# A change to a kernel

A Trainium2 kernel in raw Bass. Each change is traced through the code before it is run; then its result is given, and at the end why.

## The inputs

From the reference program:

~~~python
D_MODEL = 1024
BATCH = 1
SEQ = 256
DEPTH = 2
GDN_HEADS = 8
GDN_DK = 128
GDN_DV = 128
GDN_QK = GDN_HEADS * GDN_DK
GDN_WIDTH = GDN_HEADS * GDN_DV
GDN_CONV_CH = 2 * GDN_QK + GDN_WIDTH
CONV_WIDTH = 5
CHUNK = 64
DIFF_HEADS = 8
DIFF_DH = 64
DIFF_DV = 2 * DIFF_DH
DIFF_QK = DIFF_HEADS * 2 * DIFF_DH
DIFF_WIDTH = DIFF_HEADS * DIFF_DV
Q_BLOCK = 128
ROPE_THETA = 500000.0
ROPE_DIM = DIFF_DH // 4
EPS = 1e-6
_SEG = (GDN_QK, GDN_QK, GDN_WIDTH, 4 * GDN_HEADS, GDN_WIDTH,
        DIFF_QK, DIFF_QK, DIFF_WIDTH, DIFF_WIDTH, D_MODEL, D_MODEL)
N_IN = sum(_SEG)
SPLIT_IDX = tuple(sum(_SEG[:i + 1]) for i in range(len(_SEG) - 1))
DEPTH_2 = 1
MIX_WIDTH = D_MODEL
POOL_WIDTH = MIX_WIDTH // 2
POOL_WINDOWS = (2, 4, 8, 16)
N_POOL_GROUPS = len(POOL_WINDOWS)
POOL_GROUP_DIM = POOL_WIDTH // N_POOL_GROUPS
ATTN_WIDTH = MIX_WIDTH - POOL_WIDTH
HEAD_DIM = 64
N_ATTN_HEADS = ATTN_WIDTH // HEAD_DIM
DILATED_BRANCHES = ((128, 1), (512, 4), (2048, 16))
ATTN_BLOCK = 128
def setup_inputs(seed=0):
    out = dict(first_inputs(seed))
    for name, value in second_inputs(seed + 1).items():
        if name != "x":
            out[name + "_2"] = value
    return out
def setup_inputs(seed=0):
    import zlib
    import numpy as np
    out = dict(_drawn_inputs(seed))
    spreads = {}
    factors = {'diff_subln_w': 3.834,
     'b_router_2': 2.678,
     'b_gate_up_2': 8.0,
     'b_down_2': 8.0,
     'g_ple_2': 7.592}
    for name, (base, spread) in spreads.items():
        noise = np.random.default_rng([zlib.crc32(name.encode()), seed]).standard_normal(out[name].shape)
        drawn = base * np.exp(spread * noise) if base else spread * noise
        out[name] = __import__('jax').numpy.asarray(drawn.astype(out[name].dtype))
    for name, factor in factors.items():
        out[name] = (out[name] * factor).astype(out[name].dtype)
    return out
~~~

## The kernel

This version passes the check below. Parts that the changes do not touch are left out, as marked.

~~~python
import math
from contextlib import ExitStack
import numpy as np
import concourse.bass as bass
from concourse import mybir
F32 = mybir.dt.float32
I32 = mybir.dt.int32
ALU = mybir.AluOpType
ACT = mybir.ActivationFunctionType
AXX = mybir.AxisListType.X
P = 128
S = 256
NT = S // P
D = 1024
KC = D // P
DEPTH = 2
H = 8
PAIRS = 4
NB = 512
CH = 3 * D
CB = CH // P
TAPS = 5
PAD = TAPS // 2
AB = 3 * D
Z_A = AB + 4 * H
Q_B = Z_A + D
Z_B = Q_B + 3 * D
GATES = Z_B + D
BASE = 16
LOW, TOP = 4, 3
EPS = 1e-6
NE = 32
TOPK = 4
CAP = 64
ROUNDS = S // CAP
SLOTS = 6
RING = 5
LAYER_SLOTS = 3
ROPE_HALF = 8
NEG = -1e30
DIFF_SCALE = 64 ** -0.5
C_ID, C_TRI, C_STRICT, C_IOTA, C_LVL = 0, 128, 384, 512, 640
C_M16 = C_LVL + TOP * 2 * P
C_BLK = C_M16 + 2 * P
C_ID16 = C_BLK + P
# ... lines 46 to 51 stand in the diff
    j = np.arange(P)[:, None]
    i = np.arange(P)[None, :]
    c = np.zeros((P, C_N), np.float32)
    c[:, C_ID:C_ID + P] = j == i
    c[:, C_TRI:C_TRI + P] = j <= i
    c[:, C_TRI + P:C_TRI + 2 * P] = j >= i
    c[:, C_STRICT:C_STRICT + P] = j < i
    c[:, C_IOTA:C_IOTA + P] = i % CAP
    for n in range(TOP):
        s = 1 << (LOW + n)
        m = ((j // s) % 2 == 0) & ((i // s) % 2 == 1) & (i // (2 * s) == j // (2 * s))
        c[:, C_LVL + (2 * n) * P:C_LVL + (2 * n + 1) * P] = m
        c[:, C_LVL + (2 * n + 1) * P:C_LVL + (2 * n + 2) * P] = m.T
    same = i // BASE == j // BASE
    c[:, C_M16:C_M16 + P] = same & (j < i)
    c[:, C_M16 + P:C_M16 + 2 * P] = same & (j > i)
    c[:, C_BLK:C_BLK + P] = same
    c[:, C_ID16:C_ID16 + BASE] = j % BASE == np.arange(BASE)[None, :]
    inv = np.float64(500000.0) ** (-(np.arange(0, 2 * ROPE_HALF, 2) / (2.0 * ROPE_HALF)))
    c[:, C_MISC:C_MISC + ROPE_HALF] = inv.astype(np.float32)
    for l in range(DEPTH):
        lam = 0.8 - 0.6 * math.exp(-0.3 * l)
        c[:, C_MISC + 8 + l] = lam
        c[:, C_MISC + 10 + l] = 1.0 - lam
    band = np.zeros((S, 4, S), np.float32)
    for g, w in enumerate((2, 4, 8, 16)):
        for t in range(S):
            band[max(0, t - w + 1):t + 1, g, t] = np.float32(1.0) / np.float32(min(t + 1, w))
            band[t, g, t] -= 1.0
    q = np.arange(S)[:, None]
    k = np.arange(S)[None, :]
    d = q - k
    count = ((d >= 0) & (d <= 128)).astype(np.float32) + ((d >= 0) & (d % 4 == 0)) + ((d >= 0) & (d % 16 == 0))
    oh = np.zeros((33, 512), np.float32)
    for m in range(512):
        dist = 255 - m
        if dist < 0 or (dist > 128 and dist % 4):
            oh[32, m] = NEG
            continue
        b = dist if dist < 16 else min(31, 16 + int(math.log(dist / 16) / math.log(2048 / 16) * 16))
        oh[b, m] = 1.0
    return {"c_main": c, "c_band": band.reshape(S, 4 * S), "c_count": count.astype(np.float32), "c_bucket": oh}
def block_kernel(nc, a, out):
    ctx = ExitStack()
    with ctx:
        def sb(name, shape, dt=F32):
            return ctx.enter_context(nc.sbuf_tensor(name, shape, dt))
        sems = {}
        def s(name):
            if name not in sems:
                sems[name] = ctx.enter_context(nc.semaphore(name))
            return sems[name]
        ONCE = {
            "pe_once": ("vec_ps", "pool_ps", "pmix_ps", "boutT_ps", "logits_ps", "rank_ps", "gatesT_ps", "pT_ps"),
            "act_once": ("sincos", "vec_sb", "lam_exp", "pooled", "pmixed", "boutT", "gate_exp", "gatesT", "pT_sb"),
            "dve_once": ("ones_set", "angles", "lam_sums", "mix_gain", "top_neg", "mask_sb", "gates_sb"),
        }
        def once(signal):
            return next(s(name) for name, signals in ONCE.items() if signal in signals)
        def await_once(eng, signal):
            for name, signals in ONCE.items():
                if signal in signals:
                    eng.wait_ge(s(name), signals.index(signal) + 1)
# ... lines 115 to 179 left out
        region = sb("region", [P, 19552 + KC * NB])
# ... lines 181 to 281 left out
        for pos in range(26):
            slot = pos % LAYER_SLOTS
# ... lines 284 to 287 left out
        LOADED = [DEPTH * n + 1 for n in PER_LAYER]
        def tile_src(l, pos):
            if pos < 6:
                c = pos * NB
            elif pos < 12:
                c = Q_B + (pos - 6) * NB
            elif pos < 16:
                c = (Z_A if pos < 14 else Z_B) + (pos % 2) * NB
            elif pos < 24:
                g, kind = divmod(pos - 16, 4)
                if kind >= 2:
                    return a["w_pa" if kind == 2 else "w_pb"][l, :, g * NB:(g + 1) * NB]
                c = GATES + kind * D + g * NB
            else:
                return a["w_out"][l, :, (pos - 24) * NB:(pos - 23) * NB]
            return a["w_in"][l, :, c:c + NB]
        def tile_read(l, pos):
            if pos < 6:
                return "qkv_ps", l * 12 + 2 * (pos + 1)
            if pos < 12:
                return "seg_ps", l * 12 + 2 * (pos - 5)
            if pos < 16:
                return "z_ps", l * 8 + 2 * (pos - 11)
            if pos < 24:
                return "merge_ps1", l * 8 + pos - 15
            return "xo_ps", l * 4 + pos - 21
        lay = "(k p) n -> p k n"
        NCONST = 8 + DEPTH * 7 + 2
        @block.sync
        def _(sp):
            def load(dst, src, name, **kw):
                sp.dma_start(dst, src, **kw).then_inc(s(name), 16)
            load(c_main[:, :], a["c_main"], "const_in")
            load(x[:, :, :], a["x"][0].rearrange("(t p) c -> p t c", p=P), "const_in")
            load(wk(0)[V_NORM:V_MIX, 0:P], a["norm_w"].rearrange("l (k p) -> (l k) p", p=P), "const_in")
            for row, name in ((V_MIX, "g_mix_2"), (V_FFN, "g_ffn_2"), (V_PLE, "g_ple_2"), (V_FIN, "final_norm_w")):
                src = a[name] if name != "final_norm_w" else a[name].rearrange("(l n) -> l n", l=1)
                load(wk(0)[row:row + 8, 0:P], src.rearrange("l (k p) -> (l k) p", p=P), "const_in")
            load(wk(0)[V_POOL:V_N, 0:P], a["pool_scale_2"].rearrange("l (k p) -> (l k) p", p=P), "const_in")
            for l in range(DEPTH):
                load(wk(0)[0:TAPS * CB, (1 + l) * P:(2 + l) * P], a["conv_w"][l].rearrange("w (b p) -> (w b) p", p=P), "const_in")
                load(wab[:, l * 256:(l + 1) * 256].rearrange("p (k n) -> p k n", k=KC),
                     a["w_in"][l, :, AB:AB + 4 * H].rearrange(lay, p=P), "const_in")
                for off, n, src in ((R_GDN, P, a["gdn_norm_w"][l:l + 1, :]), (R_SUB, P, a["diff_subln_w"][l:l + 1, :]),
                                    (R_ALOG, 16, a["a_log"][l:l + 1].rearrange("o d h -> o (d h)")),
                                    (R_DT, 16, a["dt_bias"][l:l + 1].rearrange("o d h -> o (d h)")),
                                    (R_LAM, 256, a["diff_lambda"][l:l + 1].rearrange("o d h -> o (d h)"))):
                    load(rows[:, l * R_N + off:l * R_N + off + n], src.broadcast_to([P, n]), "const_in")
            load(rel[0:32, :], a["rel_bias_2"], "const_in")
            load(pos_i[:, :], a["positions"][0].rearrange("(t p) -> p t", p=P), "const_in", allow_slow_non_contiguous=True)
            read = {}
            load(bucket, a["c_bucket"], "bucket_in")
            def load_tile(dst, src, slot, reader):
                if slot in read:
                    sp.wait_ge(s(read[slot][0]), read[slot][1])
                load(dst, src, f"w_in_slot{slot}")
                read[slot] = reader
            for l in range(DEPTH):
# ... lines 346 to 352 stand in the diff
                        for rows_of, dst, name in ((0, E_all, "g_rows_in"), (4 * H, LT_all, "b_rows_in")):
                            load(dst.rearrange("p h u c -> p (h u c)"),
                                 rows_scratch[rows_of:rows_of + 4 * H, :].rearrange("(o r) c -> o (r c)", o=1).broadcast_to([P, 4 * H * P]), name)
                    if l == 0 and pos == 6:
                        sp.wait_ge(s("bias_rows"), H)
                        for h0, h1 in ((0, 5), (5, H)):
                            load(scratch[h0:h1].rearrange("h p n -> p h n"),
                                 wk(bias_at[h0], h1 - h0).rearrange("p (h n) -> p h n", n=NB), "bias_stored")
            sp.wait_ge(s("z_gated"), 8 * DEPTH)
            load(grow_l, a["final_norm_w"].rearrange("(o n) -> o n", o=1).broadcast_to([P, D]), "fnorm_in")
            for n in range(4):
                load_tile(slot_w(MIX_SLOTS[n]), a["w_in_2"][0, :, n * NB:(n + 1) * NB].rearrange(lay, p=P), MIX_SLOTS[n],
                          ("z2_ps", 2 * (n + 1)))
            read[5] = ("x_added", 4 * DEPTH)
            for n in range(2):
                load_tile(slot_w(MIX_SLOTS[4 + n]), a["w_out_2"][0, :, n * NB:(n + 1) * NB].rearrange(lay, p=P),
                          MIX_SLOTS[4 + n], ("xm_ps", n + 3))
            sp.wait_ge(s("x_added"), 4 * DEPTH)
            load(band, a["c_band"].rearrange("(t p) (g c) -> p t g c", p=P, g=4), "mix_in")
            load(count.rearrange("p (t c) -> p t c", t=NT), a["c_count"].rearrange("(t p) c -> p t c", p=P), "mix_in")
            load(wpool, a["w_pool_2"][0].rearrange("g p c -> p g c"), "mix_in")
            sp.wait_ge(s("bias_stored"), 32)
            sp.wait_ge(s("x_final"), NT)
            for t in range(NT):
                src = bass.AP(scratch.tensor, 255 - t * P, [[NB - 1, P], [P * NB, H], [1, S]])
                load(bias2.rearrange("p (h t k) -> p h t k", h=H, t=NT)[:, :, t, :], src, "mix_in")
            def bias_rows_in(row):
                for g in range(2):
                    load(bpad[32 * g:32 * g + 1, :], row[:, g * D:(g + 1) * D], "bias_in")
            def expert(e, i, slots=range(6)):
                for j in slots:
                    if i is None and j in read:
                        sp.wait_ge(s(read[j][0]), read[j][1])
                    if j < 4:
                        src = gate_up_src[ds(e * D + j * 256, 256), :].rearrange("(p k) n -> p (k n)", k=2)
                    else:
                        src = down_src[ds(e * D + (j - 4) * 512, 512), :].rearrange("(p k) n -> p (k n)", k=4)
                    if i is not None:
                        sp.wait_ge(s({3: "gate_up_ps", 5: "y_ps"}.get(j, f"w_used{j}")), i)
                    load(slot_mem(j), src, f"w_in_slot{j}")
                    if i is not None and j == 3:
                        bias_rows_in(bgu[ds(e, 1), :])
            gate_up_src = a["w_gate_up_2"][0].rearrange("e d n -> (e d) n")
            down_src = a["w_down_2"][0].rearrange("e d n -> (e d) n")
            bgu = a["b_gate_up_2"][0]
            expert(0, None, (1, 2, 3, 4))
            await_once(sp, "pooled")
            load(grow, a["g_ffn_2"].broadcast_to([P, D]), "g_ffn_in")
            sp.wait_ge(s("x_mixed"), 4)
            load(wr, a["w_router_2"][0].rearrange("(k p) e -> p k e", p=P), "ffn_in")
            load(brow, a["b_router_2"].broadcast_to([P, NE]), "ffn_in")
            load(b_down[0:NE, :], a["b_down_2"][0], "ffn_in")
            expert(0, None, (0, 5))
            load(ptok, a["p_2"][0, 0].rearrange("(t p) c -> p t c", p=P), "ple_in")
            load(grow_l, a["g_final_2"].rearrange("(o n) -> o n", o=1).broadcast_to([P, D]), "ple_in")
            bias_rows_in(bgu[0:1, :])
            sp.wait_ge(s("rounds_known"), 1)
            rounds = sp.value_load(rounds_i[0:1, 0:1], min_val=1, max_val=ROUNDS)
# ... lines 411 to 424 left out
        def _(pe):
            def w_wait(l, pos):
                slot, k = LAYER_TILES[pos]
# ... lines 428 to 454 left out
            for l in range(DEPTH):
                hb = l * H
                transpose16(blk(x), 4 * l, ("x_added", 4 * l - 2, 2) if l > 0 else None, 4)
                for t in range(NT):
                    mm = product(pb[6][:, t * 32:(t + 1) * 32], lambda k: hT[:, k, t * P:(t + 1) * P],
                                 lambda k: wab[:, l * 256 + k * 32:l * 256 + (k + 1) * 32])
                mm.then_inc(s("ab_ps"), 1)
                for u in range(12):
                    if u % 2 == 0:
                        w = w_wait(l, u // 2)
                    if u >= 4:
                        pe.wait_ge(s("qkv_sb"), l * 12 + u - 3)
                    for b in range(2):
                        c = (2 * (u % 2) + b) * P
                        mm = product(pb[u % 4][:, b * S:(b + 1) * S], lambda k: w[:, k, c:c + P], lambda k: hT[:, k, :])
                    mm.then_inc(s("qkv_ps"), 1)
                    if u == 0:
                        pe.wait_ge(s("rr_in"), NT * (l + 1))
                        for t in range(NT):
                            mm = pe.matmul(pb[4][:, t * P:(t + 1) * P], rr_in[:, t, :], ident, start=True, stop=True)
                        mm.then_inc(s("rr_ps"), 1)
                    elif l == 0 and u in (6, 7):
                        pe.wait_ge(s("bucket_in"), 16)
                        for h in range(4 * (u - 6), 4 * (u - 5)):
                            if h >= 2:
                                pe.wait_ge(s("bias_rows"), h - 1)
                            pe.matmul(pb[(4, 7)[h % 2]][:, :], rel[:, h:h + 1].broadcast_to([33, P]), bucket,
                                      start=True, stop=True).then_inc(s("bias_ps"), 1)
                    if u == 1:
                        pe.wait_ge(s("g_sb"), l + 1)
                        for d in range(2):
                            g_d = ab[:, 2 + d, :, :].rearrange("p t h -> p (t h)")
                            pe.matmul(pb[5][:, d * 16:(d + 1) * 16], tri[:, d, :], g_d, start=True, stop=True)
                            mm = pe.matmul(pb[5][:, 32 + d * 16:32 + (d + 1) * 16], ones[:, :], g_d, start=True, stop=True)
                        mm.then_inc(s("gcum_ps"), 1)
                    elif u == 4:
                        pe.wait_ge(s("gp_sb"), l + 1)
                        pe.transpose(pb[5][0:64, P:2 * P], gp, ident).then_inc(s("gpT_ps"), 1)
                def norm_sums(i):
                    pe.wait_ge(s("qk_sq"), l * 8 + i + 1)
                    if i >= 2:
                        pe.wait_ge(s("qk_ln"), l * 8 + i - 1)
                    pe.matmul(pb[6 + i % 2][:, :], ones[:, :], qk_sq[i % 2], start=True, stop=True).then_inc(s("qk_norm_ps"), 1)
                def gram(n):
                    pe.wait_ge(s("qk_unit"), l * 8 + 2 * (n // 2) + 2)
                    if n >= 2:
                        pe.wait_ge(s("gd_kkd"), hb + n - 1)
                    for t in range(NT):
                        kt, qt = head_rows(1, n, t), head_rows(0, n, t)
                        pe.matmul(pb[4 + n % 2][:, t * P:(t + 1) * P], kt, kt, start=True, stop=True)
                        mm = pe.matmul(pb[4 + n % 2][:, (2 + t) * P:(3 + t) * P], kt, qt, start=True, stop=True)
                    mm.then_inc(s("gd_kk_ps"), 1)
                for u in range(12):
                    t = u % 2
                    if t == 0:
                        w = w_wait(l, 6 + u // 2)
                    if u >= 4:
                        pe.wait_ge(s("seg_sb"), l * 12 + u - 3)
                    else:
# ... lines 514 to 525 stand in the diff
                        w_wait(l, 12 + j)
                        pe.wait_ge(s("z_low"), hb + n)
                    w = slot_w(LAYER_TILES[12 + j][0])
                    for k in parts:
                        mm = pe.matmul(pb[3][:, :], hT[:, k, t * P:(t + 1) * P], w[:, k, :], start=(k == 0), stop=(k == KC - 1))
                    if parts[-1] == KC - 1:
                        mm.then_inc(s("z_ps"), 1)
                def inverse_rows(n, q):
                    pe.wait_ge(s("gd_lvl"), (hb + n) * TOP + q + 1)
                    if q == 0:
                        pe.wait_ge(s("gd_t0"), hb + n + 1)
                    else:
                        pe.wait_ge(s("gd_t"), (hb + n) * 2 + q)
                    for u in range(4):
                        mm = pe.matmul(pb[V_BANK[q]][:, u * P:(u + 1) * P], Lv[q][:, u, :], T[:, u, :], start=True, stop=True)
                    mm.then_inc(s("gd_v_ps"), 1)
                def inverse_halves(n, q):
                    v, U, U_f = LOW + q, Us[n % 2], Us_f[n % 2]
                    pe.wait_ge(s("gd_vcopy"), (hb + n) * TOP + q + 1)
                    if q > 0:
                        pe.wait_ge(s("gd_u"), (hb + n) * TOP + q)
                    if q < 2:
                        for u in range(4):
                            mm = pe.matmul(unit_half(pb[1], u, v, 0), U[:, u, :], unit_half(V_f, u, v, 0), start=True, stop=True)
                        mm.then_inc(s("gd_tv_ps"), 1)
                    if q > 0:
                        for u in range(4):
                            mm = pe.matmul(unit_half(pb[0], u, v, 1), V[:, u, :], unit_half(U_f, u, v, 1), start=True, stop=True)
                        mm.then_inc(s("gd_vu_ps"), 1)
                def attention_qk(n):
                    if n > 0:
                        pe.wait_ge(s("at_pT"), hb + n)
                    else:
                        pe.wait_ge(s("roped"), 2 * (l + 1))
                        pe.wait_ge(s("gd_kkd"), hb + H)
                    for i, src in enumerate((qb, kb)):
                        for t in range(NT):
                            mm = pe.transpose(pb[4][:, (2 * i + t) * P:(2 * i + t + 1) * P], src[:, t, n * P:(n + 1) * P], ident)
                    mm.then_inc(s("at_qkT_ps"), 1)
                def scores(n):
                    pe.wait_ge(s("at_qkT"), hb + n + 1)
                    if hb + n > 0:
                        pe.wait_ge(s("at_y"), hb + n)
                    for m in range(2):
                        for t in range(NT):
                            mm = pe.matmul(pb[5 + m][:, t * S:(t + 1) * S], qkTh[m * 64:(m + 1) * 64, t * P:(t + 1) * P],
                                           qkTh[m * 64:(m + 1) * 64, S:2 * S], start=True, stop=True)
                        mm.then_inc(s("at_s_ps"), 1)
                def kv_rows(n):
                    pe.wait_ge(s("at_qkT"), hb + n + 1)
                    for t in range(NT):
                        pe.transpose(pb[4][:, t * P:(t + 1) * P], head_rows(1, n, t), ident)
                        mm = pe.transpose(pb[4][:, (2 + t) * P:(3 + t) * P], head_rows(2, n, t), ident)
                    mm.then_inc(s("gd_kv_ps"), 1)
                def attention_pT(n):
                    pe.wait_ge(s("at_p"), hb + n + 1)
                    pe.wait_ge(s("gd_vb"), 5 * (hb + n + 1))
                    for kt in range(NT):
# ... lines 584 to 860 left out
        def _(act):
# ... lines 862 to 900 left out
            for l in range(DEPTH):
                hb = l * H
                copies16(4 * l, lambda k: (hT[:, k, :], vec[:, l * KC + V_NORM + k:l * KC + V_NORM + k + 1]), 4)
                in_layer.fence()
                ss_rstd(in_layer)
                act.wait_ge(s("ab_ps"), l + 1)
                act.wait_ge(s("rstd"), l + 1)
                for t in range(NT):
                    last = act.activation(ab[:, :, t, :], pb[6][:, t * 32:(t + 1) * 32].rearrange("p (c h) -> p c h", c=4),
                                          ACT.Copy, scale=rstd[:, t:t + 1])
                last.then_inc(s("ab_sb"), 1)
                act.wait_ge(s("ab_neg"), l + 1)
                in_layer.link(act.activation(ab_t[:, 1], ab_t[:, 1], ACT.Exp))
                in_layer.do(act.activation(ab_t[:, 1], ab_t[:, 1], ACT.Ln, bias=one1))
                in_layer.do(act.activation(ab[:, 0:2], ab[:, 0:2], ACT.Exp, scale=-1.0))
                act.activation(ea[:, :, :], rows[:, l * R_N + R_ALOG:l * R_N + R_ALOG + 16].rearrange("p (d h) -> p d h", d=2),
                               ACT.Exp).then_inc(s("ab_exp"), 1)
                def sigmoid_unit(u):
                    act.wait_ge(s("conv_sb"), l * 12 + u + 1)
                    if u >= 2:
                        act.wait_ge(s("silu_sb"), l * 12 + u - 1)
                    act.activation(sgm[u % 2], conv_o[u % 2], ACT.Sigmoid).then_inc(s("sgm_sb"), 1)
                def unit_squares(i):
                    act.wait_ge(s("silu_sb"), l * 12 + NORM_UNITS[i] + 1)
                    if i >= 2:
                        act.wait_ge(s("qk_norm_ps"), l * 8 + i - 1)
                    act.activation(qk_sq[i % 2].rearrange("p (b c) -> p b c", b=2), qkv_unit(NORM_UNITS[i]), ACT.Square).then_inc(s("qk_sq"), 1)
                def unit_rnorms(i):
                    act.wait_ge(s("qk_norm_ps"), l * 8 + i + 1)
                    if i >= 2:
                        act.wait_ge(s("qk_unit"), l * 8 + i - 1)
                    act.activation(qk_rn[i % 2], pb[6 + i % 2][:, :], ACT.Ln, bias=eps).then_inc(s("qk_ln"), 1)
                    act.wait_ge(s("qk_ln"), l * 8 + i + 1)
                    act.activation(qk_rn[i % 2], qk_rn[i % 2], ACT.Exp, scale=-0.5).then_inc(s("qk_rn"), 1)
                def decay_exp(n):
                    for u in range(4):
                        c = n + u * H
                        last = act.activation(E_all[:, n, u, :], E_all[:, n, u, :], ACT.Relu, bias=gcum[:, c:c + 1], scale=-1.0)
                    last.then_inc(s("gd_diff"), 1)
                    act.wait_ge(s("gd_diff"), hb + n + 1)
                    act.activation(E_all[:, n], E_all[:, n], ACT.Exp, scale=-1.0).then_inc(s("gd_ex"), 1)
                for u in range(12):
                    if l == 0 and u in (7, 8):
                        for h in range(4 * (u - 7), 4 * (u - 6)):
                            act.wait_ge(s("bias_ps"), h + 1)
                            act.activation(wk(bias_at[h]), pb[(4, 7)[h % 2]][:, :], ACT.Copy).then_inc(s("bias_rows"), 1)
                    if u > 0:
                        sigmoid_unit(u - 1)
                unit_squares(0)
                unit_squares(1)
                sigmoid_unit(11)
                act.preload_act_table_set("natural_log_exp_and_others")
                act.wait_ge(s("gcum_cp"), l + 1)
                act.activation(eg[:, :], gcum[:, :], ACT.Exp)
                act.activation(gend[:, :], gend[:, :], ACT.Exp).then_inc(s("gcum_sb"), 1)
                act.wait_ge(s("g_rows_in"), 16 * (l + 1))
                for n in range(2):
                    decay_exp(n)
                for u in range(12):
                    act.wait_ge(s("seg_ps"), l * 12 + u + 1)
# ... lines 961 to 969 stand in the diff
                    if u < 6:
                        decay_exp(2 + u)
                def level_copy(n, q):
                    act.wait_ge(s("gd_v_ps"), (hb + n) * TOP + q + 1)
                    act.activation(V, units(pb[V_BANK[q]][:, :]), ACT.Copy).then_inc(s("gd_vcopy"), 1)
                def uw_copies(n):
                    act.wait_ge(s("gd_uw_ps"), hb + n + 1)
                    act.activation(wT, units(pb[7][:, 0:2 * P]), ACT.Copy).then_inc(s("gd_uw_sb"), 1)
                    act.activation(us, units(pb[2][:, :]), ACT.Copy).then_inc(s("gd_uw_sb"), 1)
                def state_copy(n):
                    act.wait_ge(s("gd_s_ps"), hb + n + 1)
                    act.activation(St, units(pb[7][:, 2 * P:4 * P]), ACT.Copy).then_inc(s("gd_s_sb"), 1)
                def query_state(n):
                    act.wait_ge(s("gd_ws_ps"), hb + n + 1)
                    for d in range(2):
                        c = n + (1 + d) * H
                        last = act.activation(qs[:, d, :], pb[2][:, (2 + d) * P:(3 + d) * P], ACT.Copy, scale=eg[:, c:c + 1])
                    last.then_inc(s("gd_qs"), 1)
                def chunk_rstd(n):
                    act.wait_ge(s("gd_osum"), hb + n + 1)
                    for t in range(NT):
                        in_head.do(act.activation(qs[:, t, :], oh[:, t, :], ACT.Square, accum_out=st_o[:, t:t + 1]))
                    in_head.fence()
                    in_head.link(act.activation(rs_o, st_o, ACT.Ln, bias=eps, scale=1.0 / P))
                    act.activation(rs_o, rs_o, ACT.Exp, scale=-0.5).then_inc(s("gd_rs"), 1)
                def attention_squares(n):
                    act.wait_ge(s("at_o_ps"), hb + n + 1)
                    for t in range(NT):
                        last = act.activation(pm[:, 0, t, 0:P], pb[5][:, t * P:(t + 1) * P], ACT.Square, accum_out=st_d[:, t:t + 1])
                    last.then_inc(s("at_ss"), 1)
                def attention_rstd(n):
                    act.wait_ge(s("at_ss"), hb + n + 1)
                    in_head.link(act.activation(rs_d, st_d, ACT.Ln, bias=eps, scale=1.0 / P))
                    act.activation(rs_d, rs_d, ACT.Exp, scale=-0.5).then_inc(s("at_rs"), 1)
                def attention_qkT(n):
                    act.wait_ge(s("at_qkT_ps"), hb + n + 1)
                    act.activation(qkTh, pb[4][:, :], ACT.Copy).then_inc(s("at_qkT"), 1)
                def attention_exps(n):
                    act.wait_ge(s("at_max"), hb + n + 1)
                    for m in range(2):
                        for t in range(NT):
                            i = 2 * m + t
                            last = act.activation(pm[:, m, t, :], pb[5 + m][:, t * S:(t + 1) * S], ACT.Exp,
                                                  bias=nmx[:, i:i + 1], scale=DIFF_SCALE, accum_out=ssum[:, i:i + 1])
                    last.then_inc(s("at_exp"), 1)
                def z_exp(n):
                    act.wait_ge(s("z_low"), hb + n + 1)
                    in_head.do(act.activation(mz, zc, ACT.Exp, scale=-1.0))
                def z_ln():
                    in_head.fence()
                    in_head.do(act.activation(mz, mz, ACT.Ln, bias=one1))
                def z_last():
                    in_head.fence()
                    act.activation(mz, mz, ACT.Exp, scale=-1.0).then_inc(s("z_exp"), 1)
                for n in range(H):
                    if n > 0:
                        uw_copies(n - 1)
# ... lines 1027 to 1171 left out
        def _(dve):
            me = Steps(dve, "dve_steps")
            in_layer = Steps(dve, "dve_layer_steps")
# ... lines 1175 to 1231 left out
            for l in range(DEPTH):
# ... lines 1233 to 1282 left out
                for u in range(12):
# ... lines 1284 to 1295 left out
                    elif u == 5:
# ... lines 1297 to 1314 left out
                def unit_norm(i):
                    dve.wait_ge(s("qk_rn"), l * 8 + i + 1)
                    qk, rn = qkv_unit(NORM_UNITS[i]), qk_rn[i % 2].rearrange("p (b c) -> p b c", b=2)
                    if NORM_UNITS[i] < 4:
                        ins = dve.scalar_tensor_tensor(qk, qk, P ** -0.5, rn, ALU.mult, ALU.mult)
                    else:
                        ins = dve.tensor_tensor(qk, qk, rn, ALU.mult)
                    ins.then_inc(s("qk_unit"), 1)
                def gram_decay(n):
                    kk4 = pb[4 + n % 2][:, :].rearrange("p (s t c) -> p s t c", s=2, t=NT)
                    dve.wait_ge(s("gd_lte"), hb + n + 1)
                    dve.wait_ge(s("gd_kk_ps"), hb + n + 1)
                    L4 = LT_all[:, n].rearrange("p (d t) c -> p d t c", d=2)
                    in_layer.do(dve.tensor_tensor(L4, L4, kk4[:, 0:1].broadcast_to([P, 2, NT, P]), ALU.mult))
                    E4 = E_all[:, n].rearrange("p (d t) c -> p d t c", d=2)
                    dve.tensor_tensor(E4, E4, kk4[:, 1:2].broadcast_to([P, 2, NT, P]), ALU.mult).then_inc(s("gd_kkd"), 1)
                def base_blocks(n):
                    in_layer.fence()
                    in_layer.link(dve.tensor_tensor(l_base.rearrange("p (d t c) -> p d t c", d=2, t=NT),
                                                    LT_all[:, n].rearrange("p (d t) c -> p d t c", d=2),
                                                    m16.unsqueeze(2).broadcast_to([P, 2, NT, P]), ALU.mult))
                    in_layer.do(dve.tensor_reduce(Lc[:, :, 2 * n:2 * n + 2, :],
                                                  l_base.rearrange("p (d t b c) -> p d t c b", d=2, t=NT, b=P // BASE), AXX, ALU.add))
                def invert_base(n0, n1):
                    a, b = 2 * n0, 2 * n1
                    in_layer.link(dve.tensor_copy(Uc[:, :, a:b, :], id16.unsqueeze(1).unsqueeze(1).broadcast_to([P, 2, b - a, BASE])))
                    def row_copies(i):
                        w = BASE - 1 - i
                        for d in range(2):
                            row, lo = (i, i + 1) if d == 0 else (BASE - 1 - i, 0)
                            in_layer.do(dve.stream_shuffle(Bc[i % 2][:, d, a:b, 0:w], Lc[:, d, a:b, lo:lo + w],
                                                           [BASE * (c // BASE) + row for c in range(32)]))
                    row_copies(0)
                    for i in range(BASE - 1):
                        w = BASE - 1 - i
                        col = across(Uc, a, b, i, BASE - 1 - i, 1).broadcast_to([P, 2, b - a, w])
                        rest = across(Uc, a, b, i + 1, 0, w)
                        prod = tc[:, :, a:b, 0:w]
                        in_layer.fence()
                        in_layer.do(dve.tensor_tensor(prod, col, Bc[i % 2][:, :, a:b, 0:w], ALU.mult))
                        if i < BASE - 2:
                            row_copies(i + 1)
                        in_layer.fence(2 if i < BASE - 2 else 0)
                        in_layer.do(dve.tensor_tensor(rest, rest, prod, ALU.subtract))
                    in_layer.fence()
                def base_inverse(n):
                    U4 = Us[n % 2].rearrange("p (d t) (b c) -> p d t b c", d=2, c=BASE)
                    for d in range(2):
                        ins = dve.tensor_tensor(U4[:, d], Uc[:, d, 2 * n:2 * n + 2, :].unsqueeze(2).broadcast_to([P, NT, P // BASE, BASE]),
                                                m_base.rearrange("p (b c) -> p b c", c=BASE).unsqueeze(1).broadcast_to([P, NT, P // BASE, BASE]),
                                                ALU.mult)
                        if d == 0:
                            in_layer.do(ins)
                    ins.then_inc(s("gd_u0"), 1)
                def base_turn(n):
                    in_layer.fence()
                    dve.wait_ge(s("gd_u0"), hb + n + 1)
# ... lines 1372 to 1402 stand in the diff
                def beta_kv(n):
                    kv = units(pb[4][:, :])
                    dve.wait_ge(s("gd_kv_ps"), hb + n + 1)
                    dve.tensor_tensor(vbeta.rearrange("p (d t) c -> p d t c", d=2),
                                      kv.rearrange("p (s t) c -> p s t c", s=2)[:, 1:2].broadcast_to([P, 2, NT, P]),
                                      ab[:, 0:2, :, n:n + 1].broadcast_to([P, 2, NT, P]), ALU.mult).then_inc(s("gd_vb"), 1)
                    for d in range(2):
                        c = n + (1 + d) * H
                        dve.tensor_scalar(kbg[:, d, :], kv[:, 1 - d, :], ab_f[:, c:c + 1], eg[:, c:c + 1],
                                          ALU.mult, ALU.mult).then_inc(s("gd_vb"), 1)
                    for d in range(2):
                        c = n + 3 * d * H
                        dve.tensor_scalar(kend[:, d, :], kv[:, d, :], gend[:, c:c + 1], None, ALU.mult).then_inc(s("gd_vb"), 1)
                def level_T(n, q):
                    v = LOW + q
                    dve.wait_ge(s("gd_tv_ps"), (hb + n) * 2 + q + 1)
                    for d in range(2):
                        ins = dve.tensor_tensor(half(T_f, d, v, 0), half(T_f, d, v, 0), half(pb[1], d, v, 0), ALU.subtract)
                    ins.then_inc(s("gd_t"), 1)
                def level_U(n, q):
                    v, U_f = LOW + q, Us_f[n % 2]
                    dve.wait_ge(s("gd_vu_ps"), (hb + n) * 2 + q)
                    for d in range(2):
                        ins = dve.tensor_tensor(half(U_f, d, v, 1), half(U_f, d, v, 1), half(pb[0], d, v, 1), ALU.subtract)
                    ins.then_inc(s("gd_u"), 1)
                def softmax_max(n):
                    for m in range(2):
                        dve.wait_ge(s("at_s_ps"), 2 * (hb + n) + m + 1)
                        in_diff.do(dve.tensor_reduce(mx[:, 2 * m:2 * m + 2], pb[5 + m][:, :].rearrange("p (t k) -> p t k", t=NT), AXX, ALU.max))
                    in_diff.fence()
                    dve.tensor_scalar(nmx, mx, -DIFF_SCALE, None, ALU.mult).then_inc(s("at_max"), 1)
                def softmax_diff(n):
                    dve.wait_ge(s("at_exp"), hb + n + 1)
                    in_diff.link(dve.reciprocal(rsum, ssum))
                    in_diff.link(dve.tensor_scalar(rsum[:, 2:4], rsum[:, 2:4], neg_lam[:, l:l + 1], None, ALU.mult))
                    for t in range(NT):
                        in_diff.do(dve.tensor_scalar(pm[:, 0, t, :], pm[:, 0, t, :], rsum[:, t:t + 1], None, ALU.mult))
                    in_diff.fence()
                    for t in range(NT):
                        ins = dve.scalar_tensor_tensor(pm[:, 0, t, :], pm[:, 1, t, :], rsum[:, 2 + t:3 + t], pm[:, 0, t, :], ALU.mult, ALU.add)
                    ins.then_inc(s("at_p"), 1)
                def attention_y(n):
                    dve.wait_ge(s("at_rs"), hb + n + 1)
                    for t in range(NT):
                        ins = dve.scalar_tensor_tensor(qb[:, t, n * P:(n + 1) * P], pb[5][:, t * P:(t + 1) * P], rs_d[:, t:t + 1],
                                                       rows[:, l * R_N + R_SUB:l * R_N + R_SUB + P], ALU.mult, ALU.mult)
                    ins.then_inc(s("at_y"), 1)
                def chunk_vnew(n):
                    dve.wait_ge(s("gd_ws_ps"), hb + n + 1)
                    dve.tensor_tensor(us[:, 1:3, :], us[:, 1:3, :], units(pb[7][:, 0:2 * P]), ALU.subtract).then_inc(s("gd_vnew"), 1)
                def chunk_sum(n):
                    dve.wait_ge(s("gd_o_ps"), hb + n + 1)
                    dve.wait_ge(s("gd_qs"), hb + n + 1)
                    for t in range(NT):
                        ins = dve.tensor_tensor(oh[:, t, :], pb[7][:, t * P:(t + 1) * P], qs[:, 1 - t, :], ALU.add)
                    ins.then_inc(s("gd_osum"), 1)
                def chunk_y(n):
# ... lines 1460 to 1737 left out
~~~

## The check

Each version is built for the chip and then run in the instruction-level simulator with its race detector on. The run must end, and the outputs must be finite and agree with the reference within bounds. A version can fail by a data race, a semaphore race, a deadlock, NaN or inf, wrong values, a read of memory that it has not written, or a refusal by the build. The simulator fills memory that was never written with NaN and refuses most reads of bytes that still belong to an earlier tile.

## Change 1, to the kernel above

~~~diff
--- before.py
+++ after.py
@@ -46,6 +46,7 @@
 C_MISC = C_ID16 + BASE
 C_N = C_MISC + 12
 V_NORM, V_MIX, V_FFN, V_PLE, V_FIN, V_POOL, V_N = 0, 16, 24, 32, 40, 48, 52
+GRAM_UNITS = (1, 3, 4, 6)
 V_BANK = (0, 0, 1)
 GATE_BANKS = ((4, 6), (5, 7))
 def shape_constants():
@@ -346,7 +347,7 @@
                 for pos in range(26):
                     slot = LAYER_TILES[pos][0]
                     load_tile(slot_w(slot), tile_src(l, pos).rearrange(lay, p=P), slot, tile_read(l, pos))
-                    if pos == 4:
+                    if pos == 5:
                         sp.wait_ge(s("gpT_sb"), l + 1)
                         load(rows_scratch, gpT, "rows_stored")
                         sp.wait_ge(s("rows_stored"), 16 * (l + 1))
@@ -514,12 +515,13 @@
                         pe.wait_ge(s("qkv_sb"), l * 12 + 9 + u)
                     mm = product(pb[u % 4][:, :], lambda k: hT[:, k, t * P:(t + 1) * P], lambda k: w[:, k, :])
                     mm.then_inc(s("seg_ps"), 1)
-                    if u in (0, 1, 2, 4):
-                        for i in range(2):
-                            norm_sums(2 * (0, 1, 2, 4, 3).index(u) + i if u < 4 else 6 + i)
-                    elif u in (3, 5, 7, 9):
-                        gram(u - 3)
-                        gram(u - 2)
+                    if u < 4:
+                        norm_sums(2 * u)
+                        norm_sums(2 * u + 1)
+                    if u in GRAM_UNITS:
+                        n = 2 * GRAM_UNITS.index(u)
+                        gram(n)
+                        gram(n + 1)
                 def z_part(n, parts):
                     j, t = divmod(n, 2)
                     if parts[0] == 0:
@@ -961,9 +963,8 @@
                     dst = (qb, kb, vb)[u // 4]
                     act.activation(dst[:, u % 2, (u // 2 % 2) * NB:(u // 2 % 2 + 1) * NB], pb[u % 4][:, :], ACT.Copy,
                                    scale=rstd[:, u % 2:u % 2 + 1]).then_inc(s("seg_sb"), 1)
-                    if u in (0, 1, 2, 4):
-                        first = 6 if u == 4 else 2 * u
-                        for i in (first, first + 1):
+                    if u < 4:
+                        for i in (2 * u, 2 * u + 1):
                             unit_rnorms(i)
                             if i + 2 < 8:
                                 unit_squares(i + 2)
@@ -1372,31 +1373,33 @@
                     if hb + n > 0:
                         dve.wait_ge(s("gd_v_ps"), TOP * (hb + n))
                     dve.transpose(T_f, Us_f[n % 2]).then_inc(s("gd_t0"), 1)
-                for i in range(4):
+                if l == 0:
+                    dve.wait_ge(s("bias_stored"), 32)
+                for i in range(2):
                     unit_norm(i)
                 for n in range(2):
                     gram_decay(n)
                     base_blocks(n)
-                for i in range(4, 6):
+                for i in range(2, 6):
                     unit_norm(i)
                 for n in range(2, 4):
                     gram_decay(n)
                     base_blocks(n)
                 for i in range(6, 8):
                     unit_norm(i)
+                for n in range(4, 6):
+                    gram_decay(n)
+                    base_blocks(n)
                 invert_base(0, 4)
                 base_inverse(0)
                 base_turn(0)
                 dve.wait_ge(s("seg_sb"), l * 12 + 4)
                 rotate(qb)
-                for n in range(4, 6):
+                for n in range(6, 8):
                     gram_decay(n)
                     base_blocks(n)
                 dve.wait_ge(s("seg_sb"), l * 12 + 8)
                 rotate(kb)
-                for n in range(6, 8):
-                    gram_decay(n)
-                    base_blocks(n)
                 dve.wait_ge(s("gcum_sb"), l + 1)
                 invert_base(4, 8)
                 ab_f = ab[:, :, :, :].rearrange("p c t h -> p (c t h)")
~~~

### Trace

1. Hunks in order.
   - A new tuple `GRAM_UNITS = (1, 3, 4, 6)`.
   - Sync: the `gpT` store and the two row broadcasts (`rows_stored`, `g_rows_in`, `b_rows_in`) move from after tile 4 to after tile 5.
   - PE: `norm_sums` (banks 6, 7) goes to u = 0..3 and `gram` (banks 4, 5) to u = 1, 3, 4, 6.
   - ScalarE: `unit_rnorms` for 6, 7 move from u = 4 to u = 3.
   - VectorE: a `bias_stored` wait of 32 in layer 0, and a new order of `unit_norm`, `gram_decay`, `base_blocks`, `rotate`.

2. Coverage. `GRAM_UNITS.index(u)` gives 0, 1, 2, 3, so n = 0, 2, 4, 6, each followed by n + 1: eight grams in order. `norm_sums(2 * u)` and `2 * u + 1` over u = 0..3 give 0..7. ScalarE has the same eight. VectorE has `unit_norm` 0-1, 2-5, 6-7 and decay 0-1, 2-3, 4-5, 6-7. Every count still ends at 8 per layer, so bases such as `l * 8` hold in layer 1.

3. Sync move. Can the tile 5 load wait on something behind the row store? Its slot's earlier reader in layer 0 is a tile before 5, so the wait is at most `qkv_ps` 10; with three slots in rotation it would be 6. PE reaches `qkv_ps` 10 without rows: its first loop waits on `qkv_sb`, `g_sb`, `gp_sb`, `rr_in` and bias items. `gpT_ps` comes after u = 4, and tile 5 is needed first at u = 10. Sync then waits `gpT_sb`, whose writer is in omitted lines; its input, `gpT_ps`, does not need tile 5 or later. The `g_rows_in` rows are first awaited by ScalarE after its first loop. No cycle arises. The store is still followed by `sp.wait_ge(s("rows_stored"), 16 * (l + 1))`, which makes the DRAM read see complete data.

4. New wait on VectorE: `bias_stored` 32. There are two loads of 16, `for h0, h1 in ((0, 5), (5, H))`, so 32 is the full total and no partial count can satisfy it. Can it hang? Sync issues them after tile 6, which needs only first-loop readers, and after `bias_rows` 8. ScalarE makes that in its first loop at u = 7, 8, from `bias_ps` produced at PE u = 6, 7. VectorE's first loop, which feeds `conv_sb`, is already behind it. PE may be held at `gram(0)` meanwhile, and sync needs nothing from there. It closes. The wait only adds order for later VectorE writes over the `wk` bias rows.

5. Start of the second loop, layer 0. PE u = 0: seg 0, then `norm_sums(0)`, `(1)` need `qk_sq` 1, 2, given by `unit_squares(0)`, `(1)` before ScalarE's second loop. ScalarE u = 0: `seg_ps` 1, `unit_rnorms(0)`, `unit_squares(2)` on `qk_norm_ps` 1, `unit_rnorms(1)`, `unit_squares(3)`, `decay_exp(2)`. VectorE: `unit_norm(0)`, `(1)` give `qk_unit` 2.

6. PE u = 1: `norm_sums(2)` needs `qk_sq` 3, `qk_ln` 1; `(3)` needs 4 and 2. All come from ScalarE u = 0. Then `gram(0)`, `gram(1)` need `qk_unit` 2, met. VectorE `gram_decay(0)` needs `gd_kk_ps` 1 and `gd_lte` 1. The incrementer of `gd_lte` is left out; its apparent feed, `decay_exp(0)`, `(1)`, precedes ScalarE's second loop. `gd_kkd` reaches 2.

7. Middle, the tight part. ScalarE u = 1: `unit_rnorms(2)` needs `qk_unit` 1, `(3)` needs 2; it makes `qk_sq` 5, 6. VectorE `unit_norm(2)`, `(3)` give `qk_unit` 4. PE u = 2: `norm_sums(4)` needs `qk_sq` 5, `qk_ln` 3. ScalarE u = 2: `unit_rnorms(4)` needs `qk_unit` 3, `(5)` needs 4. Had VectorE put `gram_decay(2)` before `unit_norm(2)`, this would lock; the new order puts `unit_norm` 2-5 first. ScalarE u = 2 also makes `qk_sq` 7, 8, waiting `qk_norm_ps` 5, 6.

8. PE u = 3: `norm_sums(6)` needs `qk_sq` 7, `qk_ln` 5; `(7)` needs 8, 6. Both exist after ScalarE u = 2. `gram(2)` needs `qk_unit` 4 and `gd_kkd` 1; `gram(3)` needs 2. VectorE, after `unit_norm(5)`, meets `gram_decay(2)`, `(3)`; `decay_exp(2)`, `(3)` ran at ScalarE u = 0, 1. ScalarE u = 3: `seg_ps` 4, `unit_rnorms(6)` needs `qk_unit` 5, `(7)` needs 6, met. VectorE `unit_norm(6)`, `(7)` follow.

9. PE u = 4: seg on bank 0 waits `seg_sb` 1; `gram(4)` needs `qk_unit` 6 and `gd_kkd` 3, `gram(5)` needs 4. `decay_exp(4)`, `(5)` are at ScalarE u = 2, 3, so `gram_decay(4)`, `(5)` proceed. PE u = 6: `gram(6)` needs `qk_unit` 8 and `gd_kkd` 5, `gram(7)` needs 6. ScalarE u = 4, 5 supply `decay_exp(6)`, `(7)` with no VectorE wait ahead. `rotate(qb)` on `seg_sb` 4 sits before `gram_decay(6)`; ScalarE passes u = 3 independently. No cycle appears.

10. Bank reuse. Banks 4 and 5 alternate, and `gram(n)` waits `gd_kkd` n - 1, the count after decay n - 2. That increment sits on the second, last reader of the bank, and the Trainium skill's VectorE page describes one in-order pipeline with a drain, so the first reader is past too. Could `gram(0)` now meet the bias copies from bank 4 or the `gpT` read of bank 5, two units earlier than before? `gram(0)` waits `qk_unit` 2, which follows `qk_rn`, issued by ScalarE after all bias copies; the skill's PSUM page calls the ScalarE queue strict FIFO. The `gpT` and `gcum` readers of bank 5 are in omitted lines; no printed ScalarE line reads them from that bank, and VectorE's first loop precedes `unit_norm`.

11. Banks 6 and 7: `norm_sums(6)` waits `qk_ln` 5, the read of sum 4; `(7)` waits 6. `qk_sq` reuse waits `qk_norm_ps` i - 1, and `qk_rn` reuse waits `qk_unit` i - 1. Indices are unchanged, so earlier issue is safe.

12. VectorE scratch. `invert_base(0, 4)` now directly follows `base_blocks(5)`, whose `Lc` reduce is only a `do`. Is `Lc` for heads 0-3 visible to the shuffles? The `fence` opening each later `base_blocks` covers them. For `invert_base(4, 8)` the reduce of head 7 is followed by `rotate(kb)` and the opening `link`, which is used elsewhere as do plus fence. `l_base` reuse is guarded by the fence at the top of `base_blocks`. Aliases of rotate scratch are in omitted lines.

13. Later users. `attention_qk(0)` waits `roped` and `gd_kkd` hb + H, both reached. Arithmetic per head is unchanged, so values should hold.

14. Weighing. No printed chain breaks. The riskiest new access is `gram(0)`/`gram(1)` writing banks 4 and 5 at u = 1, closed by `pe.wait_ge(s("qk_unit"), l * 8 + 2 * (n // 2) + 2)`. The remaining doubt is region aliasing and the omitted `gd_lte` producer. A pass is forecast.

Verdict before the run: it passes the check (chance of passing: 84 in 100).

### Result

The version passed the check. It also gave the right result on a Trainium2 chip.

## Why change 1 passed

A near version failed with a data race:

~~~text
RaceCondition: Single-core race (core 0)
WRITE(region) without proper synchronization with prior op READ(region) that updates bias_stored to 32, but this WRITE only waited on bias_stored >= 0. The prior op is SDMA packets on HWDGE queue of SP (qSPDynamicHW) engines 0,1,2,3,4,5,6,7,8,9,10,11,12,13,14,15 (#36 on engine 0).
Prior Instruction I-95 :  SP DMACopy out=[dt.float32@bias_scratch_set+327680:[[512, 128], [65536, 3], [1, 512]]] in=[dt.float32@region_set+17504:[[23648, 128], [512, 3], [1, 512]]] queue=qSPDynamicHW mode=Copy oob_is_err=True cce_op=AluOpType.bypass single_packet=False ant_dge_precooked=True  update:S[bias_stored]+=16
[cut]
~~~

From that version to this one:

~~~diff
--- before.py
+++ after.py
@@ -1374,4 +1374,6 @@
                         dve.wait_ge(s("gd_v_ps"), TOP * (hb + n))
                     dve.transpose(T_f, Us_f[n % 2]).then_inc(s("gd_t0"), 1)
+                if l == 0:
+                    dve.wait_ge(s("bias_stored"), 32)
                 for i in range(2):
                     unit_norm(i)
~~~

The most fragile place is VectorE writing into `region` while SP's bias store still reads it. SP issues the store after tile 6 and before tile 7.

The kernel before the change placed `gram(0)` at u = 3, behind PE's wait for tile 7 at u = 2. Tile 7 was queued behind the store. The Trainium skill's DMA page says that, within one queue of one SDMA engine, a later completion guarantees that earlier descriptors have finished reading. VectorE's `gram_decay(0)` and `base_blocks(0)` therefore inherited that order.

The change puts `gram(0)` at u = 1, where PE has needed only tile 6, so that chain is gone. `dve.wait_ge(s("bias_stored"), 32)` replaces it. Two loads of 16 make 32, so the wait needs both stores complete.

The near version lacks only this wait. Its message names the second store's read of `region` (three heads, the `(5, H)` part) and a WRITE that "only waited on bias_stored >= 0". The message cuts off the writer. Likely it is an early VectorE write around `base_blocks(0)`, because a VectorE wait cured it. The buffer layout is left out. The rule of order comes from the skill page, and the missing wait from the message.

The trace in hindsight. The forecast was right. Step 4 recounted the total of 32 correctly, showed the wait cannot hang and named the bias rows that it guards, but it did not see that moving `gram(0)` from u = 3 to u = 1 drops the order through tile 7. Step 14 then named banks 4 and 5 as the riskiest access and left aliasing in `region` as a remaining doubt, although the reuse of `region` was the fragile place. Steps 3, 6, 10, 12 and 14 touched left-out lines: the slot table, the `gd_lte` producer, the `gpT` readers and the scratch aliases. The pass settles that none of these fails in the simulator, and the chip run gave the right result. Steps 5 to 9 on the semaphore chain recount correctly.

To carry over. When a matmul group moves ahead of a tile wait, check whether that wait also ordered later writes behind a DMA store queued before that tile. If it did, look for an explicit wait on the store's full semaphore count before the first overwrite.
